# Narrower banded pooling matrix: constants layout and the pooling matmuls of the mixer

A Trainium2 kernel in raw Bass, reviewed for correctness before it was run.

## The reference

~~~python
import math
import jax, jax.numpy as jnp
from jax import lax
import numpy as np
D_MODEL = 1024
BATCH = 1
SEQ = 256
DEPTH = 2
HEAD_DIM = 64
ROT_DIM = HEAD_DIM // 4
ROPE_THETA = 500000.0
EPS = 1e-6
NEG = -1e30
FORCE_SCORE = 1e9
Q_BLOCK = 128
DSA_HEADS = 8
DSA_WIDTH = DSA_HEADS * HEAD_DIM
DSA_KV_RANK = 128
IDX_HEADS = 4
IDX_DIM = 64
DSA_TOPK_MAX = 256
POOL_GROUPS = 4
POOL_WINDOWS = (2, 4, 8, 16)
POOL_WIDTH = 512
POOL_GDIM = POOL_WIDTH // POOL_GROUPS
NSA_HEADS = 8
NSA_KV_HEADS = 2
NSA_REP = NSA_HEADS // NSA_KV_HEADS
NSA_WIDTH = NSA_HEADS * HEAD_DIM
NSA_KV_COLS = 2 * NSA_KV_HEADS * HEAD_DIM
CMP_LEN = 32
CMP_STRIDE = 16
CMP_HIDDEN = 128
SEL_BLOCK = 64
SEL_N = 8
WINDOW = 256
D_FF = 2816
IN_SPLITS = (
    DSA_WIDTH,
    DSA_KV_RANK,
    IDX_HEADS * IDX_DIM,
    IDX_DIM,
    IDX_HEADS,
    POOL_WIDTH,
    NSA_WIDTH,
    NSA_KV_COLS,
    NSA_KV_COLS,
    NSA_KV_COLS,
    NSA_HEADS * 3,
    3 * D_MODEL,
)
N_IN = sum(IN_SPLITS)
kernel_name = "hybrid_dsa_pool_nsa_macaron"
def rms_norm(x, g):
    x32 = x.astype(jnp.float32)
    y = x32 * lax.rsqrt(jnp.mean(x32 * x32, axis=-1, keepdims=True) + EPS)
    return (y * g.astype(jnp.float32)).astype(x.dtype)
def swiglu(x, w_gate, w_up, w_down):
    return (jax.nn.silu(x @ w_gate) * (x @ w_up)) @ w_down
def rope_tables(positions):
    inv_freq = ROPE_THETA ** (-jnp.arange(0, ROT_DIM, 2, dtype=jnp.float32) / ROT_DIM)
    ang = positions.astype(jnp.float32)[..., None] * inv_freq
    return jnp.cos(ang), jnp.sin(ang)
def partial_rope(x, cos, sin):
    half = ROT_DIM // 2
    shape = cos.shape[:2] + (1,) * (x.ndim - 3) + (half,)
    c = cos.reshape(shape)
    s = sin.reshape(shape)
    x1 = x[..., :half].astype(jnp.float32)
    x2 = x[..., half:ROT_DIM].astype(jnp.float32)
    r1 = (x1 * c - x2 * s).astype(x.dtype)
    r2 = (x2 * c + x1 * s).astype(x.dtype)
    return jnp.concatenate([r1, r2, x[..., ROT_DIM:]], axis=-1)
def masked_softmax(s, mask):
    return jax.nn.softmax(jnp.where(mask, s.astype(jnp.float32), NEG), axis=-1)
def dsa_mixer(q, c_kv, iq, ik, iw, kv_norm, w_ukv, cos, sin):
    B, S = q.shape[:2]
    q = partial_rope(q.reshape(B, S, DSA_HEADS, HEAD_DIM), cos, sin) * (HEAD_DIM ** -0.5)
    kv = rms_norm(c_kv, kv_norm) @ w_ukv
    k = partial_rope(kv[..., :HEAD_DIM], cos, sin)
    v = kv[..., HEAD_DIM:]
    iq = partial_rope(iq.reshape(B, S, IDX_HEADS, IDX_DIM), cos, sin) * (IDX_DIM ** -0.5)
    ik = partial_rope(ik, cos, sin)
    iw = (iw * (IDX_HEADS ** -0.5)).astype(jnp.float32)
    top_k = min(DSA_TOPK_MAX, S // 4)
    key_pos = jnp.arange(S)
    gather = jax.vmap(lambda table, idx: table[idx])
    def block(q0):
        t = q0 + jnp.arange(Q_BLOCK)
        qb = lax.dynamic_slice_in_dim(q, q0, Q_BLOCK, axis=1)
        iqb = lax.dynamic_slice_in_dim(iq, q0, Q_BLOCK, axis=1)
        iwb = lax.dynamic_slice_in_dim(iw, q0, Q_BLOCK, axis=1)
        logits = jnp.einsum('bqhd,bsd->bqhs', iqb, ik).astype(jnp.float32)
        score = jnp.einsum('bqhs,bqh->bqs', jax.nn.relu(logits), iwb)
        score = jnp.where(key_pos[None, None, :] <= t[None, :, None], score, NEG)
        _, sel = lax.top_k(score, top_k)
        kg = gather(k, sel)
        vg = gather(v, sel)
        s = jnp.einsum('bqhd,bqkd->bhqk', qb, kg)
        p = masked_softmax(s, (sel <= t[None, :, None])[:, None])
        return jnp.einsum('bhqk,bqkd->bqhd', p.astype(vg.dtype), vg)
    out = lax.map(block, jnp.arange(S // Q_BLOCK) * Q_BLOCK)
    return out.transpose(1, 0, 2, 3, 4).reshape(B, S, DSA_WIDTH)
def pool_mixer(u, pool_w, pool_scale):
    B, S, _ = u.shape
    u32 = u.reshape(B, S, POOL_GROUPS, POOL_GDIM).astype(jnp.float32)
    csum = jnp.pad(jnp.cumsum(u32, axis=1), ((0, 0), (1, 0), (0, 0), (0, 0)))
    t = jnp.arange(S)
    pooled = []
    for g, w in enumerate(POOL_WINDOWS):
        lo = jnp.maximum(t + 1 - w, 0)
        cnt = (t + 1 - lo).astype(jnp.float32)
        win_sum = csum[:, 1:, g] - csum[:, lo, g]
        pooled.append(win_sum / cnt[None, :, None] - u32[:, :, g])
    pooled = jnp.stack(pooled, axis=2).astype(u.dtype)
    y = jnp.einsum('bsgc,gcd->bsgd', pooled, pool_w)
    return y.reshape(B, S, POOL_WIDTH) * pool_scale
def nsa_mixer(q, kv_cmp, kv_sel, kv_win, gates, cmp_pos, cmp_w1, cmp_w2, cos, sin):
    B, S = q.shape[:2]
    G, R = NSA_KV_HEADS, NSA_REP
    q = partial_rope(q.reshape(B, S, G, R, HEAD_DIM), cos, sin) * (HEAD_DIM ** -0.5)
    def split_kv(kv):
        kv = kv.reshape(B, S, 2, G, HEAD_DIM)
        return partial_rope(kv[:, :, 0], cos, sin), kv[:, :, 1]
    kc_tok, vc_tok = split_kv(kv_cmp)
    ks, vs = split_kv(kv_sel)
    kw, vw = split_kv(kv_win)
    n_cmp = (S - CMP_LEN) // CMP_STRIDE + 1
    cmp_start = jnp.arange(n_cmp) * CMP_STRIDE
    cmp_end = cmp_start + CMP_LEN - 1
    tok_idx = cmp_start[:, None] + jnp.arange(CMP_LEN)[None, :]
    def compress(x, pos, w1, w2):
        blocks = x[:, tok_idx] + pos[None, None, :, None, :]
        flat = blocks.transpose(0, 1, 3, 2, 4).reshape(B, n_cmp, G, CMP_LEN * HEAD_DIM)
        return jax.nn.gelu(flat @ w1) @ w2
    kc = compress(kc_tok, cmp_pos[0], cmp_w1[0], cmp_w2[0])
    vc = compress(vc_tok, cmp_pos[1], cmp_w1[1], cmp_w2[1])
    n_blk = S // SEL_BLOCK
    blk = jnp.arange(n_blk)
    sel_start = blk * SEL_BLOCK
    overlap = jnp.clip(jnp.minimum(cmp_end[:, None], sel_start[None, :] + SEL_BLOCK - 1)
                       - jnp.maximum(cmp_start[:, None], sel_start[None, :]) + 1, 0)
    cmp_to_sel = overlap.astype(jnp.float32) / CMP_LEN
    n_sel = min(SEL_N, n_blk)
    ks_g = ks.transpose(0, 2, 1, 3)
    vs_g = vs.transpose(0, 2, 1, 3)
    kw_pad = jnp.pad(kw, ((0, 0), (WINDOW, 0), (0, 0), (0, 0)))
    vw_pad = jnp.pad(vw, ((0, 0), (WINDOW, 0), (0, 0), (0, 0)))
    gate = jax.nn.sigmoid(gates.reshape(B, S, G, R, 3).astype(jnp.float32)).astype(q.dtype)
    gather = jax.vmap(jax.vmap(lambda table, idx: table[idx]))
    blk_off = jnp.arange(SEL_BLOCK)
    win_off = jnp.arange(WINDOW + Q_BLOCK) - WINDOW
    def block(q0):
        t = q0 + jnp.arange(Q_BLOCK)
        qb = lax.dynamic_slice_in_dim(q, q0, Q_BLOCK, axis=1)
        gb = lax.dynamic_slice_in_dim(gate, q0, Q_BLOCK, axis=1)
        s_c = jnp.einsum('bqgrd,bngd->bgrqn', qb, kc)
        m_c = cmp_end[None, :] <= t[:, None]
        p_c = masked_softmax(s_c, m_c) * jnp.any(m_c, axis=-1)[:, None]
        o_c = jnp.einsum('bgrqn,bngd->bqgrd', p_c.astype(vc.dtype), vc)
        imp = jnp.einsum('bgrqn,nj->bgqj', p_c, cmp_to_sel)
        forced = (blk[None, :] == 0) | (blk[None, :] == (t // SEL_BLOCK)[:, None])
        admissible = sel_start[None, :] <= t[:, None]
        imp = jnp.where(forced, FORCE_SCORE, jnp.where(admissible, imp, NEG))
        _, sel = lax.top_k(imp, n_sel)
        tok = (sel[..., None] * SEL_BLOCK + blk_off).reshape(B, G, Q_BLOCK, n_sel * SEL_BLOCK)
        k_s = gather(ks_g, tok)
        v_s = gather(vs_g, tok)
        s_s = jnp.einsum('bqgrd,bgqtd->bgrqt', qb, k_s)
        p_s = masked_softmax(s_s, (tok <= t[None, None, :, None])[:, :, None])
        o_s = jnp.einsum('bgrqt,bgqtd->bqgrd', p_s.astype(v_s.dtype), v_s)
        k_w = lax.dynamic_slice_in_dim(kw_pad, q0, WINDOW + Q_BLOCK, axis=1)
        v_w = lax.dynamic_slice_in_dim(vw_pad, q0, WINDOW + Q_BLOCK, axis=1)
        kpos = q0 + win_off
        diff = t[:, None] - kpos[None, :]
        m_w = (kpos[None, :] >= 0) & (diff >= 0) & (diff < WINDOW)
        s_w = jnp.einsum('bqgrd,bkgd->bgrqk', qb, k_w)
        p_w = masked_softmax(s_w, m_w)
        o_w = jnp.einsum('bgrqk,bkgd->bqgrd', p_w.astype(v_w.dtype), v_w)
        o = gb[..., 0:1] * o_c + gb[..., 1:2] * o_s + gb[..., 2:3] * o_w
        return o.reshape(B, Q_BLOCK, NSA_WIDTH)
    out = lax.map(block, jnp.arange(S // Q_BLOCK) * Q_BLOCK)
    return out.transpose(1, 0, 2, 3).reshape(B, S, NSA_WIDTH)
def setup_inputs(seed: int = 0) -> dict:
    key = jax.random.key(seed)
    ks = jax.random.split(key, 32)
    def nrm(k, shape, scale):
        return jax.random.normal(k, shape, jnp.float32) * scale
    def gain(k, shape):
        return 1.0 + 0.05 * jax.random.normal(k, shape, jnp.float32)
    L, D, F = DEPTH, D_MODEL, D_FF
    start = jax.random.randint(ks[1], (BATCH, 1), 0, 1024)
    positions = (start + jnp.arange(SEQ, dtype=jnp.int32)[None, :]).astype(jnp.int32)
    return {
        "x": nrm(ks[0], (BATCH, SEQ, D), 1.0),
        "positions": positions,
        "ffn1_norm": gain(ks[2], (L, D)),
        "ffn1_gate": nrm(ks[3], (L, D, F), D ** -0.5),
        "ffn1_up": nrm(ks[4], (L, D, F), D ** -0.5),
        "ffn1_down": nrm(ks[5], (L, F, D), F ** -0.5),
        "mix_norm": gain(ks[6], (L, D)),
        "w_in": nrm(ks[7], (L, D, N_IN), D ** -0.5),
        "dsa_kv_norm": gain(ks[8], (L, DSA_KV_RANK)),
        "dsa_w_ukv": nrm(ks[9], (L, DSA_KV_RANK, 2 * HEAD_DIM), DSA_KV_RANK ** -0.5),
        "pool_w": nrm(ks[10], (L, POOL_GROUPS, POOL_GDIM, POOL_GDIM), POOL_GDIM ** -0.5),
        "pool_scale": gain(ks[11], (L, POOL_WIDTH)),
        "nsa_cmp_pos": nrm(ks[12], (L, 2, CMP_LEN, HEAD_DIM), 0.02),
        "nsa_cmp_w1": nrm(ks[13], (L, 2, CMP_LEN * HEAD_DIM, CMP_HIDDEN), (CMP_LEN * HEAD_DIM) ** -0.5),
        "nsa_cmp_w2": nrm(ks[14], (L, 2, CMP_HIDDEN, HEAD_DIM), CMP_HIDDEN ** -0.5),
        "proj_a": nrm(ks[15], (L, DSA_WIDTH, D), DSA_WIDTH ** -0.5),
        "proj_b": nrm(ks[16], (L, POOL_WIDTH, D), POOL_WIDTH ** -0.5),
        "proj_c": nrm(ks[17], (L, NSA_WIDTH, D), NSA_WIDTH ** -0.5),
        "w_out": nrm(ks[18], (L, D, D), D ** -0.5),
        "ffn2_norm": gain(ks[19], (L, D)),
        "ffn2_gate": nrm(ks[20], (L, D, F), D ** -0.5),
        "ffn2_up": nrm(ks[21], (L, D, F), D ** -0.5),
        "ffn2_down": nrm(ks[22], (L, F, D), F ** -0.5),
        "final_norm": gain(ks[23], (D,)),
    }
def reference(x, positions, ffn1_norm, ffn1_gate, ffn1_up, ffn1_down, mix_norm, w_in,
              dsa_kv_norm, dsa_w_ukv, pool_w, pool_scale, nsa_cmp_pos, nsa_cmp_w1, nsa_cmp_w2,
              proj_a, proj_b, proj_c, w_out, ffn2_norm, ffn2_gate, ffn2_up, ffn2_down, final_norm):
    cos, sin = rope_tables(positions)
    offsets = [int(o) for o in np.cumsum(IN_SPLITS)[:-1]]
    for l in range(DEPTH):
        x = x + 0.5 * swiglu(rms_norm(x, ffn1_norm[l]), ffn1_gate[l], ffn1_up[l], ffn1_down[l])
        h = rms_norm(x, mix_norm[l])
        (a_q, a_ckv, a_iq, a_ik, a_iw, b_u, c_q, c_kv_cmp, c_kv_sel, c_kv_win, c_gate,
         merge_gate) = jnp.split(h @ w_in[l], offsets, axis=-1)
        y_a = dsa_mixer(a_q, a_ckv, a_iq, a_ik, a_iw, dsa_kv_norm[l], dsa_w_ukv[l], cos, sin)
        y_b = pool_mixer(b_u, pool_w[l], pool_scale[l])
        y_c = nsa_mixer(c_q, c_kv_cmp, c_kv_sel, c_kv_win, c_gate,
                        nsa_cmp_pos[l], nsa_cmp_w1[l], nsa_cmp_w2[l], cos, sin)
        g_a, g_b, g_c = jnp.split(jax.nn.sigmoid(merge_gate), 3, axis=-1)
        merged = g_a * (y_a @ proj_a[l]) + g_b * (y_b @ proj_b[l]) + g_c * (y_c @ proj_c[l])
        x = x + merged @ w_out[l]
        x = x + 0.5 * swiglu(rms_norm(x, ffn2_norm[l]), ffn2_gate[l], ffn2_up[l], ffn2_down[l])
    return rms_norm(x, final_norm)
_drawn_inputs = setup_inputs
def setup_inputs(seed=0):
    import zlib
    import numpy as np
    out = dict(_drawn_inputs(seed))
    spreads = {}
    factors = {'dsa_kv_norm': 4.217, 'nsa_cmp_pos': 8.0}
    for name, (base, spread) in spreads.items():
        noise = np.random.default_rng([zlib.crc32(name.encode()), seed]).standard_normal(out[name].shape)
        drawn = base * np.exp(spread * noise) if base else spread * noise
        out[name] = __import__('jax').numpy.asarray(drawn.astype(out[name].dtype))
    for name, factor in factors.items():
        out[name] = (out[name] * factor).astype(out[name].dtype)
    return out
~~~

## The kernel before

This version passed the check below.

Parts that the change does not touch are left out, as marked.

~~~python
import math
from contextlib import ExitStack
import numpy as np
import concourse.bass as bass
from concourse import mybir
F32 = mybir.dt.float32
F32R = mybir.dt.float32r
I32 = mybir.dt.int32
ALU = mybir.AluOpType
ACT = mybir.ActivationFunctionType
AX = mybir.AxisListType
P = 128
L, S, D, F = 2, 256, 1024, 2816
TOKS = S // P
KT = D // P
HD, HALF_ROT = 64, 8
EPS = 1e-6
NEG = -1e30
TAKEN = -3e38
THETA = 500000.0
TOPK = min(256, S // 4)
N_CMP = (S - 32) // 16 + 1
WINDOWS = (2, 4, 8, 16)
UNIT = 2048
RING = 3
CREDIT = RING
PARTS = 2
PART = UNIT // PARTS
FCH = 256
FI = F // FCH
FFN_UNITS = 3 * FI
MIX_UNITS = 33
LAYER_UNITS = 2 * FFN_UNITS + MIX_UNITS
assert FFN_UNITS % RING == 0 and MIX_UNITS % RING == 0
PAD_UNITS = RING
C_CKV, C_IK, C_IW, C_GATE = 0, 128, 192, 196
C_S = 220
C_IQ, C_KVC, C_KVS, C_KVW, C_QN, C_QD, C_U = 220, 476, 732, 988, 1244, 1756, 2268
ZC = 2780
Z_CHUNKS = 6
CHUNKS = 12
W_G1, W_GM, W_G2, W_KVG, W_PSC, W_POS = 0, 8, 16, 24, 25, 29
W_UKV, W_POOL, W_W2 = 61, 189, 701
W_SMALL = 829
W1C = 2 * 16 * P
K_ID, K_FREQ = 0, 128
KC_FIRST = K_FREQ + HALF_ROT
K_CB, K_CMPB, K_VALID, K_BAND = (KC_FIRST + o for o in (0, 256, 288, 290))
KC = K_BAND + 4 * 384
BATCHES = (
    [("sel", qt, g) for qt in range(2) for g in range(2)]
    + [("win", qt, g) for qt in range(2) for g in range(2)]
    + [("cmp", qt, 0) for qt in range(2)]
    + [("dsa", qt, g) for qt in range(2) for g in range(2)]
)
NB = len(BATCHES)
LEAD = 2
WARM_UP = 16
def keys_of(b):
    kind, qt, _ = BATCHES[b]
    return N_CMP if kind == "cmp" else P * (qt + 1)
def heads_of(b):
    return 8 if BATCHES[b][0] == "cmp" else 4
def turns_of(b):
    kind, qt, _ = BATCHES[b]
    if kind == "cmp":
        return [[(h, 0) for h in range(4)], [(h, 0) for h in range(4, 8)]]
    blocks = [(h, kb) for h in range(4) for kb in range(qt + 1)]
    return [blocks[i : i + 4] for i in range(0, len(blocks), 4)]
def turn_names(b):
    return [f"p{b}_{j}" for j in range(len(turns_of(b)))]
def turn_order():
    names = ["ckv", "kv", "ik", "iq", "kd", "kvc", "ksw", "qn0", "qn1", "hid", "qd0", "qd1", "gelt", "cmpo"]
    names += turn_names(0)
    extra = {0: ["band0"], 1: ["band1"], 2: ["yb0"], 3: ["yb1"]}
    for k in range(12):
        names += turn_names(k + 1) + extra.get(k, [])
    names += ["yc0", "yc1"] + turn_names(13) + ["ya0", "ya1", "mg0", "mg1", "mg2", "mg3"]
    return names
TURNS = turn_order()
TURN_AT = {n: i for i, n in enumerate(TURNS)}
PER_BANK = [len(TURNS[0::2]), len(TURNS[1::2])]
def trunk(nc, x_in, pos_in, stream, small_in, w1_in, const_in, final_in, out):
    ctx = ExitStack()
    with ctx:
        def sb(name, shape, dt=F32):
            return ctx.enter_context(nc.sbuf_tensor(name, shape, dt))
        def sem(name):
            return ctx.enter_context(nc.semaphore(name))
        raw = [sb(f"raw{i}", [P, UNIT]) for i in range(RING)]
        whi = [sb(f"whi{i}", [P, UNIT], F32R) for i in range(RING)]
        wlo = [sb(f"wlo{i}", [P, UNIT], F32R) for i in range(RING)]
        x = sb("x", [P, TOKS, D])
        xhi = sb("xhi", [P, KT, S], F32R)
        xlo = sb("xlo", [P, KT, S], F32R)
        z = sb("z", [P, TOKS, ZC])
        gates = sb("gates", [P, TOKS, 3 * D])
        gain = z[:, 0, 0:D]
        w1 = gates[:, :, :].rearrange("p t c -> p (t c)")[:, 0:W1C].rearrange("p (y k h) -> p y k h", y=2, k=16)
        ybhi = sb("ybhi", [P, 4, S], F32R)
        yblo = sb("yblo", [P, 4, S], F32R)
        small = sb("small", [P, W_SMALL])
        const = sb("const", [P, KC])
        ident = const[:, K_ID : K_ID + P]
        shared_q = sb("shared_q", [P, 2048])
        qnT = shared_q[:, 0:1024].rearrange("p (a t) -> p a t", a=4)
        qdT = shared_q[:, 1024:2048].rearrange("p (a t) -> p a t", a=4)
        h = shared_q[:, 0:512].rearrange("p (t c) -> p t c", t=TOKS)
        tg = shared_q[:, 512:1024].rearrange("p (t c) -> p t c", t=TOKS)
        hThi = [ybhi[:, 0:2, :], ybhi[:, 2:4, :]]
        hTlo = [yblo[:, 0:2, :], yblo[:, 2:4, :]]
        ikd = sb("ikd", [P, TOKS, 2, HD])
        kd = sb("kd", [P, TOKS, 2, HD])
        iqT = sb("iqT", [P, 2, S])
        oacc = iqT[:, :, :].rearrange("p a t -> p (a t)")
        ikT = sb("ikT", [P, S])
        kdT = sb("kdT", [P, S])
        kswT = sb("kswT", [P, 2, S])
        zkv = sb("zkv", [P, TOKS, P])
        ckvT = sb("ckvT", [P, S])
        kvcT = sb("kvcT", [P, 4, S])
        pooledT = kvcT
        sm = sb("sm", [P, 1024])
        probs = sb("probs", [P, 1024])
        pT = sb("pT", [P, 8, P])
        y = sb("y", [P, TOKS, 2, 512])
        work = sb("work", [P, TOKS, S])
        top8 = sb("top8", [P, TOKS, 8])
        trig = sb("trig", [P, 2, TOKS, 16])
        cos16, sin16 = trig[:, 0], trig[:, 1]
        rot = sb("rot", [P, 2, TOKS, 8, 16])
        stat = sb("stat", [P, 64])
        ss, ms, msh, rs, t0, t1, rs_half, rs_sq = (stat[:, 2 * i : 2 * i + 2] for i in range(8))
        sskv, kms, kmsh, rkv, kt0, kt1 = (stat[:, 16 + 2 * i : 18 + 2 * i] for i in range(6))
        unread = stat[:, 28:29]
        posf = stat[:, 30:32]
        negmax = stat[:, 32:40]
        rowmax = stat[:, 40:48]
        sums = [stat[:, 48 + 8 * i : 56 + 8 * i] for i in range(2)]
        sig = sb("sig", [P, TOKS, 24])
        fac = sb("fac", [P, 8])
        windows = sm[:, 0 : 2 * 16 * 2 * N_CMP].rearrange("p (y k g n) -> p y k g n", y=2, k=16, g=2)
        ROWS = 2 * N_CMP
        hid_v, hid_t = oacc[0:ROWS, 0:256], oacc[0:ROWS, 256:512]
        gelT = oacc[:, 0 : 2 * ROWS].rearrange("p (y n) -> p y n", y=2)
        kcT = sb("kcT", [P, 16])
        vc = ikd[:, 0, :, :]
        posi = sb("posi", [P, TOKS], I32)
        ang = rot[:, 0, :, :, :].rearrange("p t h d -> p (t h d)")[:, 0 : 5 * 16].rearrange("p (s t f) -> p s t f", s=5, t=TOKS)
        def bank(name):
            return ctx.enter_context(nc.psum_tensor(name, [P, 512], F32))
        G = [bank("G0"), bank("G1")]
        T = [bank("T0"), bank("T1")]
        SC = [bank("SC0"), bank("SC1")]
        O = [bank("O0"), bank("O1")]
        ACC = [[SC[0], SC[1]], [O[0], O[1]]]
        raw_in = [sem(f"raw_in{i}") for i in range(RING)]
        hi_done = sem("hi_done")
        lo_done = sem("lo_done")
        unit_used = sem("unit_used")
        x_in_sem = [sem(f"x_in_sem{i}") for i in range(TOKS)]
        first_const_in_sem = sem("first_const_in_sem")
        const_in_sem = sem("const_in_sem")
        pos_in_sem = sem("pos_in_sem")
        small_in_sem = sem("small_in_sem")
        w1_in_sem = sem("w1_in_sem")
        final_in_sem = sem("final_in_sem")
        x_up = sem("x_up")
        xt_filled = sem("xt_filled")
# ... lines 170 to 220 left out
        def filled(l, name):
            return l * len(TURNS) + TURN_AT[name] + 1
        def wait_drained(eng, l, *names, opening=None):
            last = [0, 0]
            for i in map(TURN_AT.get, names):
                last[i % 2] = max(last[i % 2], i // 2 + 1)
            if opening is not None:
                i = TURN_AT[opening]
                last[i % 2] = max(last[i % 2], i // 2)
            for b in range(2):
                if last[b]:
# ... lines 232 to 244 left out
        OPENING = [(0, 0), (1, 0), (0, 1), (1, 1)]
# ... lines 246 to 251 left out
        BY_HALF = [(0, 0), (1, 0), (0, 1), (1, 1)]
        def lift_of(l, which):
            return l * 3 + which
        LIFT_GAIN = [W_G1, W_GM, W_G2]
        LIFT_LEAD = [3, 11, 3]
        LIFT_NEEDS = [[1, 2, 3, 4], [1, 2, 3, 4], [1, 3, 3, 4]]
        MERGED_ORDER = BY_HALF
        @block.sync
        def _(sp):
# ... lines 261 to 263 left out
            sp.dma_start(x[:, 0, :], x_v[:, 0, :]).then_inc(x_in_sem[0], 16)
            sp.dma_start(const[:, 0:KC_FIRST], const_in[:, 0:KC_FIRST]).then_inc(first_const_in_sem, 16)
            load_unit(0, slice(0, 1))
            sp.dma_start(small[:, :], small_in[0, :, :]).then_inc(small_in_sem, 16)
            load_unit(1, slice(1, 2))
            sp.dma_start(x[:, 1, :], x_v[:, 1, :]).then_inc(x_in_sem[1], 16)
            load_unit(2, slice(2, 3))
            sp.dma_start(const[:, KC_FIRST:KC], const_in[:, KC_FIRST:KC]).then_inc(const_in_sem, 16)
            n_units = L * LAYER_UNITS + PAD_UNITS
            with sp.Fori(1, n_units // RING) as r:
# ... lines 274 to 289 left out
        def _(pool):
# ... lines 291 to 314 left out
            then(pool.tensor_copy(posf, posi[:, :]))
            freq = const[:, K_FREQ : K_FREQ + HALF_ROT].unsqueeze(1).to_broadcast([P, TOKS, HALF_ROT])
            then(pool.tensor_tensor(a0, posf.unsqueeze(2).to_broadcast([P, TOKS, HALF_ROT]), freq, ALU.mult))
            magic = 1.5 * 2.0**23
# ... lines 319 to 346 left out
            with pool.Fori(0, L) as l:
                steps.restart()
                pool.wait_ge(gz_drained, l * 24 + 3)
                rope(z[:, :, C_IK : C_IK + HD], 1, False)
                src = z[:, :, C_IK : C_IK + HD].unsqueeze(2).to_broadcast([P, TOKS, 2, HD])
                pool.tensor_copy(ikd[:, :, :, :], src).then_inc(roped, 1)
# ... lines 353 to 357 left out
                pool.wait_ge(roped, l * 8 + 3)
                rope(zkv[:, :, 0:HD], 1, False)
                src = zkv[:, :, 0:HD].unsqueeze(2).to_broadcast([P, TOKS, 2, HD])
                pool.tensor_copy(kd[:, :, :, :], src).then_inc(roped, 1)
# ... lines 362 to 369 left out
                pool.wait_ge(shifted, l * 16 + 16)
                for gg in range(4):
                    y_, g = gg // 2, gg % 2
                    for ko in range(2):
                        k = slice(8 * ko, 8 * ko + 8)
                        tokens = kvcT[:, gg, 16 * ko : 16 * ko + 16 * N_CMP].rearrange(
                            "p (n k two) -> p k n two", k=8, two=2)[:, :, :, 0]
                        posn = small[:, W_POS + 16 * y_ + 8 * ko : W_POS + 16 * y_ + 8 * ko + 8]
# ... lines 378 to 385 left out
        def _(act):
# ... lines 387 to 479 left out
            def mixer(l):
# ... lines 481 to 522 left out
                def drain_probs(b):
# ... lines 524 to 526 left out
                    for j, name in enumerate(turn_names(b)):
                        n = len(turns_of(b)[j])
                        drain(
                            name, pT[0:rows, 4 * j : 4 * j + n, :].rearrange("p b q -> p (b q)"),
# ... lines 531 to 606 left out
                for k in range(12):
# ... lines 608 to 614 left out
                    if k < 2:
                        drain(
                            f"band{k}", pooledT[:, 2 * k : 2 * k + 2, :].rearrange("p g t -> p (g t)"),
                            turn_bank(f"band{k}")[:, :],
                        )
                    elif k < 4:
                        name = f"yb{k - 2}"
                        act.wait_ge(t_filled, filled(l, name))
                        for g in range(2):
                            gg = 2 * (k - 2) + g
                            ins = act.activation(
                                ybhi[:, gg, :], turn_bank(name)[:, g * S : (g + 1) * S], ACT.Copy,
                                scale=small[:, W_PSC + gg : W_PSC + gg + 1],
                            )
                        ins.then_inc(t_hi_done, 1)
# ... lines 630 to 667 left out
        def _(dve):
# ... lines 669 to 787 left out
            def mixer(l):
                at = FFN_UNITS
                then = steps.then
                def index_scores(qt):
# ... lines 792 to 794 left out
                    for hh in range(4):
# ... lines 796 to 799 left out
                        else:
# ... lines 801 to 804 left out
                            else:
                                then(ins)
                    then(dve.tensor_tensor(w, w, const[:, K_CB + S - n : K_CB + S], ALU.add))
                def topk_round():
                    for qt in range(2):
                        ins = dve.max(top8[:, qt, :], work[:, qt, 0 : P * (qt + 1)])
                    then(ins)
                    for qt in range(2):
# ... lines 813 to 815 left out
                def selection_bias():
# ... lines 817 to 820 left out
                    for qt in range(2):
                        n = P * (qt + 1)
                        w = work[:, qt, 0:n]
                        ins = dve.tensor_tensor(w, w, const[:, K_CB + S - n : K_CB + S], ALU.min)
                    then(ins)
                def mask_and_max(b):
# ... lines 827 to 829 left out
                    if kind == "cmp":
                        bias = const[:, K_CMPB + 16 * qt : K_CMPB + 16 * qt + n]
                    elif kind == "dsa":
                        bias = work[:, qt, 0:n]
                    else:
                        bias = const[:, K_CB + S - n : K_CB + S]
                    dve.wait_ge(s_filled, l * (NB + 2) + b + 3)
                    if b:
                        dve.wait_ge(exp_done, l * NB + b)
                    dve.memset(unread, 0.0)
                    for hh in range(nh):
                        ins = dve.tensor_tensor_reduce(
                            sm[:, hh * w : hh * w + n], SC[hh % 2][:, (hh // 2) * n : (hh // 2 + 1) * n], bias,
                            1.0, -3.4e38, ALU.add, ALU.max, rowmax[:, hh : hh + 1],
                        )
                    ins.then_inc(s_drained, 1)
                    dve.wait_ge(s_drained, l * (NB + 2) + b + 3)
                    dve.tensor_scalar(negmax[:, 0:nh], rowmax[:, 0:nh], -0.125, None, ALU.mult).then_inc(negmax_done, 1)
                def drain_o(b):
# ... lines 849 to 853 left out
                    if kind != "dsa":
                        j = ("cmp", "sel", "win").index(kind)
                        gate = sig[:, qt, 8 * j + 4 * g : 8 * j + 4 * g + nh]
                        if kind == "cmp":
                            then(dve.scalar_tensor_tensor(
                                f, f, const[:, K_VALID + qt : K_VALID + qt + 1], gate, ALU.mult, ALU.mult))
                        else:
                            then(dve.tensor_tensor(f, f, gate, ALU.mult))
# ... lines 862 to 933 left out
                for k in range(12):
# ... lines 935 to 944 left out
                    if 2 <= k < 4:
                        name = f"yb{k - 2}"
                        dve.wait_ge(t_hi_done, l * 10 + k - 1)
                        for g in range(2):
                            gg = 2 * (k - 2) + g
                            ins = dve.scalar_tensor_tensor(
                                yblo[:, gg, :], turn_bank(name)[:, g * S : (g + 1) * S],
                                small[:, W_PSC + gg : W_PSC + gg + 1], ybhi[:, gg, :].bitcast(F32),
                                ALU.mult, ALU.subtract)
                        mark_drained(ins, name)
# ... lines 955 to 1022 left out
        def _(pe):
            def mm3(o, ahi, alo, bhi, blo, first, last):
                pe.matmul(o, ahi, bhi, start=first, stop=False)
                pe.matmul(o, ahi, blo, start=False, stop=False)
                return pe.matmul(o, alo, bhi, start=False, stop=last)
            def wait_part(l, n, part):
                pe.wait_ge(lo_done, part_value(n, part, l * LAYER_UNITS))
# ... lines 1030 to 1052 left out
            def ffn(l, occ):
# ... lines 1054 to 1056 left out
                if occ == 0:
                    lift(l, 0, 0, 0)
                    lift(l, 0, 0, 1)
                def gate_up(i, tok, peeled=False):
                    slot = at if peeled else at - 1
                    base = l * LAYER_UNITS + (0 if peeled else i * RING)
# ... lines 1063 to 1078 left out
                def turn_h(n):
# ... lines 1080 to 1084 left out
                    ins.then_inc(ht_filled, 1)
                def down(n, base, u, first=False, between=None, turn=None):
                    s, j = u % RING, 1 if between else 0
                    pe.wait_ge(ht_lo_done, n)
# ... lines 1089 to 1128 left out
            def mixer(l):
# ... lines 1130 to 1181 left out
                    if kind == "dsa" and qt == 0 and g == 0:
                        wait_drained(pe, l, "qd0", "qd1", "kd")
                    qT = qdT if kind == "dsa" else qnT
                    keys = {"sel": kswT[:, 0, :], "win": kswT[:, 1, :], "cmp": kcT, "dsa": kdT}[kind]
                    pairs = range(4) if kind == "cmp" else range(2 * g, 2 * g + 2)
                    scores(b + 2, qT, keys, pairs, qt, keys_of(b))
                def batch_turn(b):
                    n = keys_of(b)
                    w = 16 if n == N_CMP else n
                    bw = min(n, P)
                    pe.wait_ge(exp_done, l * NB + b + 1)
                    for j, name in enumerate(turn_names(b)):
                        turn(
                            name, [probs[:, hh * w + kb * P : hh * w + kb * P + bw] for hh, kb in turns_of(b)[j]],
                            rows=bw)
                def batch_values(b):
                    kind, qt, g = BATCHES[b]
                    if b >= 2:
                        pe.wait_ge(o_drained, l * NB + b - 1)
                    wait_drained(pe, l, *turn_names(b))
                    for j, name in enumerate(turn_names(b)):
                        for n, (hh, kb) in enumerate(turns_of(b)[j]):
                            grp = hh % 2
                            if kind == "cmp":
                                lhs, rhs, last = pT[0:N_CMP, 4 * j + n, :], vc[0:N_CMP, grp, :], True
                            else:
                                v = {
                                    "sel": z[:, kb, C_KVS + 128 + HD * grp : C_KVS + 128 + HD * (grp + 1)],
                                    "win": z[:, kb, C_KVW + 128 + HD * grp : C_KVW + 128 + HD * (grp + 1)],
                                    "dsa": zkv[:, kb, HD:P],
                                }[kind]
                                lhs, rhs, last = pT[:, 4 * j + n, :], v, kb == qt
                            ins = pe.matmul(O[b % 2][:, hh * HD : (hh + 1) * HD], lhs, rhs, start=kb == 0, stop=last)
                    ins.then_inc(o_filled, 1)
                def wait_roped(n):
                    pe.wait_ge(roped, l * 8 + n)
                def pairs_of(col, n):
                    return [z[:, tok, col + P * pr : col + P * (pr + 1)] for pr in n for tok in range(TOKS)]
                chunk(0, 0)
                lift(l, 1, 1, 0)
                lift(l, 1, 1, 1)
                chunk(1, 0)
                chunk(0, 1)
                chunk(1, 1)
                pe.wait_ge(gz_drained, l * 24 + 3)
                turn("ckv", [z[:, tok, C_CKV : C_CKV + P] for tok in range(TOKS)])
                chunk(2, 0)
                t = open_turn("kv", "ckv")
                for tok in range(TOKS):
                    ins = pe.matmul(
                        t[:, tok * P : (tok + 1) * P], ckvT[:, tok * P : (tok + 1) * P], small[:, W_UKV : W_UKV + P],
                        start=True, stop=True)
                ins.then_inc(t_filled, 1)
                wait_roped(2)
                turn("ik", [ikd[:, tok, :, :].rearrange("p a d -> p (a d)") for tok in range(TOKS)])
                chunk(2, 1)
                turn("iq", pairs_of(C_IQ, range(2)))
                chunk(3, 0)
                wait_roped(4)
                turn("kd", [kd[:, tok, :, :].rearrange("p a d -> p (a d)") for tok in range(TOKS)])
                turn("kvc", pairs_of(C_KVC, range(2)))
                wait_drained(pe, l, "ik", "iq")
                scores(0, iqT, ikT, range(2), 0, P)
                chunk(3, 1)
                wait_roped(6)
                turn("ksw", pairs_of(C_KVS, [0]) + pairs_of(C_KVW, [0]))
                scores(1, iqT, ikT, range(2), 1, S)
                chunk(4, 0)
                wait_roped(7)
                turn("qn0", pairs_of(C_QN, [0, 1]))
                turn("qn1", pairs_of(C_QN, [2, 3]))
                chunk(4, 1)
                t = open_turn("hid")
                pe.wait_ge(windows_done, l + 1)
                pe.wait_ge(w1_in_sem, l * 16 + 16)
                for y_ in range(2):
                    for k in range(16):
                        ins = pe.matmul(
                            t[0:ROWS, P * y_ : P * (y_ + 1)], windows[:, y_, k, :, :].rearrange("p g n -> p (g n)"),
                            w1[:, y_, k, :], start=k == 0, stop=k == 15)
                ins.then_inc(t_filled, 1)
                chunk(5, 0)
                wait_roped(8)
                turn("qd0", pairs_of(C_QD, [0, 1]))
                turn("qd1", pairs_of(C_QD, [2, 3]))
                batch_scores(0)
                t = open_turn("gelt")
                pe.wait_ge(gelu_done, l + 1)
                for y_ in range(2):
                    ins = pe.matmul(
                        t[:, ROWS * y_ : ROWS * (y_ + 1)], hid_t[:, P * y_ : P * (y_ + 1)], ident[0:ROWS, 0:ROWS],
                        start=True, stop=True)
                ins.then_inc(t_filled, 1)
                chunk(5, 1)
                t = open_turn("cmpo", "gelt")
                for g in range(2):
                    pe.matmul(
                        t[g * HD : (g + 1) * HD, 0:N_CMP], small[:, W_W2 : W_W2 + HD],
                        gelT[:, 0, g * N_CMP : (g + 1) * N_CMP], start=True, stop=True)
                for g in range(2):
                    ins = pe.matmul(
                        t[0:N_CMP, 64 + g * HD : 64 + (g + 1) * HD], gelT[:, 1, g * N_CMP : (g + 1) * N_CMP],
                        small[:, W_W2 + HD : W_W2 + 2 * HD], start=True, stop=True)
                ins.then_inc(t_filled, 1)
                batch_turn(0)
                batch_scores(1)
                for k in range(12):
                    c, tok = Z_CHUNKS + k // 2, k % 2
                    chunk(c, tok)
                    batch_values(k)
                    batch_turn(k + 1)
                    if k + LEAD < NB:
                        batch_scores(k + LEAD)
                    if k < 2:
                        pe.wait_ge(const_in_sem, 16)
                        pe.wait_ge(gz_drained, l * 24 + 12)
                        t = open_turn(f"band{k}")
                        for g in range(2):
                            gg = 2 * k + g
                            u = [z[:, tk, C_U + gg * P : C_U + (gg + 1) * P] for tk in range(TOKS)]
                            band = const[:, K_BAND + gg * 384 : K_BAND + (gg + 1) * 384]
                            pe.matmul(t[:, g * S : (g + 1) * S], u[0], band[:, 0:S], start=g == 0, stop=False,
                                      skip_group_check=True)
                            ins = pe.matmul(t[:, g * S + P : (g + 1) * S], u[1], band[:, S : S + P], start=False,
                                            stop=True, skip_group_check=True)
                        ins.then_inc(t_filled, 1)
                    elif k < 4:
                        t = open_turn(f"yb{k - 2}", f"band{k - 2}")
                        for g in range(2):
                            gg = 2 * (k - 2) + g
                            ins = pe.matmul(
                                t[:, g * S : (g + 1) * S], small[:, W_POOL + gg * P : W_POOL + (gg + 1) * P],
                                pooledT[:, gg, :], start=True, stop=True)
                        ins.then_inc(t_filled, 1)
                def y_tiles(branch, tok):
                    return [y[:, tok, branch, k * P : (k + 1) * P] for k in range(4)]
                def project(b_, half, hi, lo, k0, toks=range(TOKS)):
                    for tok in toks:
                        f = 24 + 4 * b_ + 2 * half + tok
                        if f < 26:
                            pe.wait_ge(gz_drained, l * 24 + f - 1)
                        else:
                            pe.wait_ge(gp_drained, l * 12 + f - 25)
                        ins = unit_gemm(tok, 23 + 2 * b_ + half, hi, lo, k0, tok, True, True)
                        ins.then_inc(unit_used if tok else g_filled, 1)
                pe.wait_ge(y_done, l * 2 + 2)
                turn("yc0", y_tiles(1, 0))
                turn("yc1", y_tiles(1, 1))
                wait_drained(pe, l, "yb0", "yb1")
                project(0, 0, ybhi, yblo, 0)
                batch_values(12)
                batch_turn(13)
                project(0, 1, ybhi, yblo, 0)
                batch_values(13)
                wait_drained(pe, l, "yc0", "yc1")
                project(1, 0, xhi, xlo, 0)
                pe.wait_ge(o_drained, l * NB + NB)
                turn("ya0", y_tiles(0, 0))
                turn("ya1", y_tiles(0, 1))
                project(1, 1, xhi, xlo, 0)
                wait_drained(pe, l, "ya0", "ya1")
                project(2, 0, xhi, xlo, 4)
                def turn_mg(j):
                    tok, half = MERGED_ORDER[j]
                    pe.wait_ge(merged_done, l * 4 + j + 2)
                    turn(f"mg{j}", [gates[:, tok, D + half * 512 + k * P : D + half * 512 + (k + 1) * P] for k in range(4)])
                project(2, 1, xhi, xlo, 4, toks=[0])
                turn_mg(0)
                turn_mg(1)
                project(2, 1, xhi, xlo, 4, toks=[1])
                turn_mg(2)
                for n in range(2):
                    for tok in range(TOKS):
                        f = 36 + 2 * n + tok
                        if n == 0:
                            pe.wait_ge(gp_drained, l * 12 + f - 25)
                        else:
                            pe.wait_ge(x_up, lift_of(l, 2) * 4 + f - 37)
                        for a in range(2):
                            u = 29 + 2 * n + a
                            if n and tok:
                                lift(l, 2, 0, a)
                            wait_drained(pe, l, f"mg{MERGED_ORDER.index((tok, a))}")
                            ins = unit_gemm(tok, u, xhi, xlo, 4 * a, tok, a == 0, a == 1)
                            if tok and a == 0:
                                ins.then_inc(unit_used, 1)
                            if n == 0 and tok == 0 and a == 0:
                                turn_mg(3)
                        ins.then_inc(unit_used if tok else g_filled, 1)
            pe.nop().then_inc(unit_used, CREDIT)
            pe.wait_ge(first_const_in_sem, 16)
            for _ in range(WARM_UP):
                pe.transpose(SC[0][:, 0:P], ident, ident)
            with pe.Fori(0, L) as l:
                ffn(l, 0)
                mixer(l)
                ffn(l, 1)
IN_SPLITS = (512, 128, 256, 64, 4, 512, 512, 256, 256, 256, 24, 3072)
PAIRED = [0, 4, 1, 5, 2, 6, 3, 7]
def _tiles(w):
    k, n = w.shape
    return w.reshape(k // P, P, n).transpose(1, 0, 2).reshape(P, -1)
def _ffn_units(gate, up, down):
    units = []
    def gu(i):
        c = slice(i * FCH, (i + 1) * FCH)
        w = np.concatenate([gate[:, c], up[:, c]], axis=1)
        units.extend([_tiles(w[:512]), _tiles(w[512:])])
    def dn(i):
        units.append(_tiles(down[i * FCH : (i + 1) * FCH]))
    gu(0)
    for i in range(1, FI):
        gu(i)
        dn(i - 1)
    dn(FI - 1)
    return units
def _mix_units(w_in, pa, pb, pc, w_out):
    offs = np.cumsum((0,) + IN_SPLITS)
    q, ckv, iq, ik, iw, u, cq, kvc, kvs, kvw, gate, merge = (
        w_in[:, offs[i] : offs[i + 1]] for i in range(len(IN_SPLITS)))
    cq = cq.reshape(D, 8, HD)[:, PAIRED].reshape(D, 512)
    gate = gate.reshape(D, 8, 3)[:, PAIRED].transpose(0, 2, 1).reshape(D, 24)
    pc = pc.reshape(8, HD, D)[PAIRED].reshape(512, D)
    cols = np.concatenate([ckv, ik, iw, gate, iq, kvc, kvs, kvw, cq, q, u, merge], axis=1)
    first = np.zeros((P, UNIT), np.float32)
    first[:, : KT * C_S] = _tiles(cols[:, :C_S])
    units = [first]
    for c in range(CHUNKS - 1):
        w = cols[:, C_S + c * 512 : C_S + (c + 1) * 512]
        units += [_tiles(w[:512]), _tiles(w[512:])]
    for w in (pb, pc, pa):
        units += [_tiles(w[:, :512]), _tiles(w[:, 512:])]
    for n in range(2):
        w = w_out[:, n * 512 : (n + 1) * 512]
        units += [_tiles(w[:512]), _tiles(w[512:])]
    return units
def _constants():
    c = np.zeros((P, KC), np.float32)
    r = np.arange(P)
    c[:, K_ID : K_ID + P] = np.eye(P)
    c[:, K_CB + P : K_CB + 2 * P] = np.where(r[None, :] <= r[:, None], 0.0, NEG)
    ends = np.arange(N_CMP) * 16 + 31
    for qt in range(2):
        t = qt * P + r
        ok = ends[None, :] <= t[:, None]
        c[:, K_CMPB + 16 * qt : K_CMPB + 16 * qt + N_CMP] = np.where(ok, 0.0, NEG)
        c[:, K_VALID + qt] = ok.any(axis=1)
    for g, w in enumerate(WINDOWS):
        s, t = np.arange(S)[:, None], np.arange(S)[None, :]
        band = ((s <= t) & (s > t - w)) / np.minimum(t + 1, w) - (s == t)
        c[:, K_BAND + g * 384 : K_BAND + g * 384 + S] = band[:P]
        c[:, K_BAND + g * 384 + S : K_BAND + (g + 1) * 384] = band[P:, P:]
    exps = -np.arange(0, 2 * HALF_ROT, 2, dtype=np.float32) / np.float32(2 * HALF_ROT)
    c[:, K_FREQ : K_FREQ + HALF_ROT] = np.float64(THETA) ** exps.astype(np.float64)
    return c
def kernel(x, positions, ffn1_norm, ffn1_gate, ffn1_up, ffn1_down, mix_norm, w_in,
           dsa_kv_norm, dsa_w_ukv, pool_w, pool_scale, nsa_cmp_pos, nsa_cmp_w1, nsa_cmp_w2,
           proj_a, proj_b, proj_c, w_out, ffn2_norm, ffn2_gate, ffn2_up, ffn2_down, final_norm):
    import concourse.bacc as _bacc
    from concourse.bass_utils import run_bass_kernel_spmd as _run
    a = [np.asarray(v) for v in (
        x, positions, ffn1_norm, ffn1_gate, ffn1_up, ffn1_down, mix_norm, w_in, dsa_kv_norm, dsa_w_ukv, pool_w,
        pool_scale, nsa_cmp_pos, nsa_cmp_w1, nsa_cmp_w2, proj_a, proj_b, proj_c, w_out, ffn2_norm, ffn2_gate,
        ffn2_up, ffn2_down, final_norm)]
    (x, positions, ffn1_norm, ffn1_gate, ffn1_up, ffn1_down, mix_norm, w_in, dsa_kv_norm, dsa_w_ukv, pool_w,
     pool_scale, nsa_cmp_pos, nsa_cmp_w1, nsa_cmp_w2, proj_a, proj_b, proj_c, w_out, ffn2_norm, ffn2_gate,
     ffn2_up, ffn2_down, final_norm) = a
    units = []
    small = np.zeros((L + 1, P, W_SMALL), np.float32)
    w1 = np.zeros((L, P, W1C), np.float32)
    for l in range(L):
        units += _ffn_units(ffn1_gate[l], ffn1_up[l], ffn1_down[l])
        units += _mix_units(w_in[l], proj_a[l], proj_b[l], proj_c[l], w_out[l])
        units += _ffn_units(ffn2_gate[l], ffn2_up[l], ffn2_down[l])
        s = small[l]
        s[:, W_G1 : W_G1 + 8] = ffn1_norm[l].reshape(8, P).T
        s[:, W_GM : W_GM + 8] = mix_norm[l].reshape(8, P).T
        s[:, W_G2 : W_G2 + 8] = ffn2_norm[l].reshape(8, P).T
        s[:, W_KVG] = dsa_kv_norm[l]
        s[:, W_PSC : W_PSC + 4] = pool_scale[l].reshape(4, P).T
        s[:, W_POS : W_POS + 32] = nsa_cmp_pos[l].reshape(2, 16, P).transpose(2, 0, 1).reshape(P, 32)
        s[:, W_UKV : W_UKV + P] = dsa_w_ukv[l]
        s[:, W_POOL : W_POOL + 512] = pool_w[l].transpose(1, 0, 2).reshape(P, 512)
        s[:, W_W2 : W_W2 + P] = nsa_cmp_w2[l].transpose(1, 0, 2).reshape(P, P)
        w1[l] = nsa_cmp_w1[l].reshape(2, 16, P, P).transpose(2, 0, 1, 3).reshape(P, W1C)
    units += [np.zeros((P, UNIT), np.float32)] * PAD_UNITS
    arrays = {
        "x_in": x.reshape(S, D), "pos_in": positions.reshape(TOKS, P).T, "stream": np.stack(units), "small_in": small,
        "w1_in": w1, "const_in": _constants(), "final_in": final_norm,
    }
    nc = _bacc.Bacc("TRN2", target_bir_lowering=False, num_devices=1)
    args = []
    for name, v in arrays.items():
        arrays[name] = v = np.ascontiguousarray(v)
        args.append(nc.dram_tensor(name, v.shape, mybir.dt.from_np(v.dtype), kind="ExternalInput").ap())
    args.append(nc.dram_tensor("out", (S, D), F32, kind="ExternalOutput").ap())
    trunk(nc, *args)
    r = _run(nc, [arrays], core_ids=[0])
    return r.results[0]["out"].reshape(1, S, D)
~~~

## The change

The pooling mixer multiplies the two token tiles of `u` by a banded matrix held in `const`. The widest window is 16, so rows 0..127 of the band have no entry past column 142. The change stores and streams only `BAND0 = P + max(WINDOWS)` = 144 columns of that half instead of 256. This shortens four fp32 matmuls per layer and takes 448 columns off the constant tensor and its load.

~~~diff
--- before.py
+++ after.py
@@ -45,9 +45,11 @@
 W1C = 2 * 16 * P
 K_ID, K_FREQ = 0, 128
 KC_FIRST = K_FREQ + HALF_ROT
 K_CB, K_CMPB, K_VALID, K_BAND = (KC_FIRST + o for o in (0, 256, 288, 290))
-KC = K_BAND + 4 * 384
+BAND0 = P + max(WINDOWS)
+BANDC = BAND0 + P
+KC = K_BAND + len(WINDOWS) * BANDC
 BATCHES = (
     [("sel", qt, g) for qt in range(2) for g in range(2)]
     + [("win", qt, g) for qt in range(2) for g in range(2)]
     + [("cmp", qt, 0) for qt in range(2)]
@@ -1298,12 +1300,12 @@
                         t = open_turn(f"band{k}")
                         for g in range(2):
                             gg = 2 * k + g
                             u = [z[:, tk, C_U + gg * P : C_U + (gg + 1) * P] for tk in range(TOKS)]
-                            band = const[:, K_BAND + gg * 384 : K_BAND + (gg + 1) * 384]
-                            pe.matmul(t[:, g * S : (g + 1) * S], u[0], band[:, 0:S], start=g == 0, stop=False,
+                            band = const[:, K_BAND + gg * BANDC : K_BAND + (gg + 1) * BANDC]
+                            pe.matmul(t[:, g * S : g * S + BAND0], u[0], band[:, 0:BAND0], start=g == 0, stop=False,
                                       skip_group_check=True)
-                            ins = pe.matmul(t[:, g * S + P : (g + 1) * S], u[1], band[:, S : S + P], start=False,
+                            ins = pe.matmul(t[:, g * S + P : (g + 1) * S], u[1], band[:, BAND0:BANDC], start=False,
                                             stop=True, skip_group_check=True)
                         ins.then_inc(t_filled, 1)
                     elif k < 4:
                         t = open_turn(f"yb{k - 2}", f"band{k - 2}")
@@ -1428,10 +1430,11 @@
         c[:, K_VALID + qt] = ok.any(axis=1)
     for g, w in enumerate(WINDOWS):
         s, t = np.arange(S)[:, None], np.arange(S)[None, :]
         band = ((s <= t) & (s > t - w)) / np.minimum(t + 1, w) - (s == t)
-        c[:, K_BAND + g * 384 : K_BAND + g * 384 + S] = band[:P]
-        c[:, K_BAND + g * 384 + S : K_BAND + (g + 1) * 384] = band[P:, P:]
+        o = K_BAND + g * BANDC
+        c[:, o : o + BAND0] = band[:P, :BAND0]
+        c[:, o + BAND0 : o + BANDC] = band[P:, P:]
     exps = -np.arange(0, 2 * HALF_ROT, 2, dtype=np.float32) / np.float32(2 * HALF_ROT)
     c[:, K_FREQ : K_FREQ + HALF_ROT] = np.float64(THETA) ** exps.astype(np.float64)
     return c
 def kernel(x, positions, ffn1_norm, ffn1_gate, ffn1_up, ffn1_down, mix_norm, w_in,
~~~

## The check

The check is the build for the chip, then a run in the instruction-level simulator with its race detector on. The run must end, and the outputs must be finite and agree with the reference within bounds. The ways it can end:

A. it passes
B. a data race: two accesses to the same memory (SBUF, PSUM or DRAM) that nothing orders, a PSUM bank conflict among them
C. a semaphore race: a wait that different increments can meet, or an increment or clear that is not ordered with a wait and can change what the wait sees
D. deadlock or hang: instructions wait on each other for ever, whether the build finds the cycle, the simulator stops, or the run times out
E. NaN or inf turns up in an output or on the way
F. wrong values: finite, but they differ from the reference by more than the check allows
G. a read of memory that was never written or still holds another tile's data, or an access out of bounds
H. the build refuses the kernel: no space, an operand or instruction that the hardware rules do not allow, or a check of the builder such as low-precision accumulation
I. the chip stops the program with an error

## The review, before the run

**PSUM written-bits, the riskiest place.** Before the change, the first matmul of each group covered all 256 columns of its half bank. The second matmul then only accumulated. Now the first covers `t[:, g * S : g * S + BAND0]` and the second covers `t[:, g * S + P : (g + 1) * S]`. One start=False instruction therefore meets two kinds of column.

- g=0, first matmul: `start=g == 0` is true. By the Trainium skill's PSUM page, this clears the bits of the whole 2 KiB bank on every quadrant written, and the output has 128 partitions. Columns 0..143 are overwritten and their bits set.
- g=0, second matmul, columns 128..255: 128..143 have the bit set and add; 144..255 have it clear and overwrite.
- g=1, first matmul, columns 256..399: bits are still clear, so it overwrites without a start.
- g=1, second matmul, columns 384..511: 384..399 add; 400..511 overwrite.

The same page gives the add-or-overwrite choice element by element, so a mixed output is legal. The old kernel already relied on the bank-wide clear: g=1 began with start=False in a bank where earlier four-block turns had left data, and that version passed. The new reliance is only on the choice being made per column within one instruction. `skip_group_check=True` remains on both matmuls, so the group check does not object to the overlap.

**Coverage of the drain.** `band{k}` is drained as `turn_bank(f"band{k}")[:, :]`, all 512 columns. The writes cover 0..143 ∪ 128..255 and 256..399 ∪ 384..511, so no column is stale or unwritten.

**Is the dropped part zero?** An entry needs `s > t - w` with s ≤ 127 and w ≤ 16, so t ≤ 142. The `-(s == t)` term needs t ≤ 127. Columns 144..255 of `band[:P]` are exactly zero for every window. The omitted work was an addition of zero.

**Layout.** K_BAND = 136 + 290 = 426, BANDC = 144 + 128 = 272, KC = 426 + 4·272 = 1514. Group 3 occupies 1242..1513, the end of the tensor. The host writes `band[:P, :BAND0]` at `o` and `band[P:, P:]` at `o + BAND0`. The device reads `band[:, 0:BAND0]` and `band[:, BAND0:BANDC]`. Widths match outputs: 144 to 144 and 128 to 128. `WINDOWS` and `P` are defined above their new use.

**Allocation and DMA.** `const`, `_constants()` and the load `const[:, KC_FIRST:KC]` all take KC, so sizes agree. The tensor shrinks by 448·4 = 1792 bytes per partition, a multiple of 32, so later tensors keep their alignment. K_CB, K_CMPB and K_VALID lie before K_BAND and do not move.

**Ordering.** The constants are awaited by `pe.wait_ge(const_in_sem, 16)`. The `u` columns are awaited by `gz_drained` at `l * 24 + 12`, which is six chunks by two tiles; chunk 5 covers exactly 2268..2779. `open_turn` still guards reuse of the bank. `ins.then_inc(t_filled, 1)` is still attached to the last matmul, and the two matmuls to the overlapping columns run in order on one engine. No increment, wait or trip count changes in either layer.

**Numerics and rules.** Operands stay fp32 with a 144-column moving operand, inside one bank and below 512. Each result is the former sum without the added zeros.

**Least trust:** the second band matmul, whose output is partly accumulated and partly overwritten. It fails only if written-bits were followed more coarsely than per column, which the rule contradicts.

A 89%, B 1%, C 1%, D 1%, E 1%, F 4%, G 1%, H 1%, I 1%.

Forecast: A.

## The result

The version passed the check.

## Which parts matter

Each of these was run through the same check:

- the change without its part at lines 1302 to 1305 (from `band = const[:, K_BAND + gg * 384 : K_BAND + (gg + 1) * 384]`) of the kernel before: was refused by the build ("IndexError: slice (Some(1194), Some(1578), None) for dimension 1 is out of range [0, 1514] for [128, 1514] /   line 1481, in kernel: trunk(nc, *args) /   line 1024, in trunk: @block.tensor")
- the change without its part at lines 1432 to 1433 (from `c[:, K_BAND + g * 384 : K_BAND + g * 384 + S] = band[:P]`) of the kernel before: was refused by the build ("ValueError: could not broadcast input array from shape (128,128) into shape (128,64) /   line 1472, in kernel: "w1_in": w1, "const_in": _constants(), "final_in": final_norm, /   line 1435, in _constants: c[:, K_BAND + g * 384 + S : K_BAND + (g + 1) * 384] = band[P:, P:]")

## Why

The change rests on three things: the dropped columns are zero, host and device agree on the new layout, and PSUM gives the right sum when the two matmuls of a group only partly overlap. No synchronisation moved.

**Dropped columns.** The band is `((s <= t) & (s > t - w)) / np.minimum(t + 1, w) - (s == t)`. For the first token tile s is at most 127, and w is at most 16, so a nonzero entry needs t at most 142. `BAND0 = P + max(WINDOWS)` is 144, which keeps columns 0..143; column 143 is a spare zero. Columns 144..255 added only zero before. A constant two smaller, 142, would lose the entry at s = 127, t = 142 of the widest window and give wrong values there (not run).

**Layout.** `BANDC` is 144 + 128 = 272 and `KC` is 426 + 4·272 = 1514. The host writes at `o = K_BAND + g * BANDC`, and the device slices `const[:, K_BAND + gg * BANDC : K_BAND + (gg + 1) * BANDC]`. The runs with a part left out show that both must move together.

- With the old device slice, group 2 starts at 426 + 768 = 1194 and ends at 1578. The build refused `slice (Some(1194), Some(1578), None)` against 1514. Groups 0 and 1 would already have read wrong columns (group 0 from its column 144 on, group 1 from 810 instead of 698), but those slices are in range, so no bounds check sees them.
- With the old host writes, the second piece of group 2 runs from 1450 to 1578. NumPy clips it at 1514, which leaves 64 columns for a 128-column array, and the assignment failed.

Both slips were caught before the simulator because the tensor had become too short for the old stride.

**PSUM.** Within a group the first matmul writes 144 columns and the second starts at column 128 with `start=False`. For g = 0 the first has `start=g == 0`, which clears the written-bits of the whole bank on all four quadrants. It overwrites 0..143 and sets their bits. The second then adds in 128..143 and overwrites 144..255, where the bits are clear. For g = 1 nothing has set bits 256..511 since that clear. The first matmul overwrites 256..399, and the second adds in 384..399 and overwrites 400..511.

The two ranges leave no hole, so the drain of `turn_bank(f"band{k}")[:, :]` finds all 512 columns fresh. `start=True` on a second matmul would have overwritten the 16 overlap columns and lost the first tile's share (not run).

**Order.** Both matmuls run on the tensor engine in program order. `ins.then_inc(t_filled, 1)` still hangs on the last one. The waits on `const_in_sem` and `gz_drained` and the call to `open_turn` are unchanged.

**What is not settled.** Neither partial run reached the simulator, so neither tests the mixed add-and-overwrite matmul by itself. That part rests on the full version passing and on the written-bits rule. No time was shown, so the gain is unknown.

## On a chip

The second band matmul needs the chip to choose add or overwrite by column within one instruction, and needs the first `start` of the bank to clear all 512 columns. "PSUM — Partial Sum Buffer" of the Trainium skill reports both as trn2 behaviour, with bits per 32-partition quadrant and fp32 column, and the output here fills all 128 partitions. Nothing shown runs this kernel on a chip.

## The review in hindsight

The forecast of A was right. The step that decided it was the column count: "128..143 have the bit set and add; 144..255 have it clear and overwrite", together with the finding that the two ranges cover the whole drained bank.

The bound "so t ≤ 142" closed the numeric question. The layout sums, with `KC` = 1514, agree with the size in the build's refusal of the partial version.

The review also noticed that the version before already depended on the bank-wide clear for g = 1. That reduced the new risk to one point, and it named that point as the place of least trust. No real flaw stands out.

## What to carry to other kernels

When a matmul is narrowed so that it no longer covers the range of the one that accumulates after it, list the written-bit state of every column: which add, which overwrite, and whether the drain reads any column that neither wrote. Prove that the dropped columns are zero at the extreme index, here s = 127 with the widest window. When a packed constant's stride changes, check writer and reader together: of the four groups, the old device slice went out of range only from the third on, and the two before it would have read wrong columns within bounds.
